# A change to a kernel

A Trainium2 kernel in raw Bass. Each change is traced through the code before it is run; then its result is given, and at the end why.

## The inputs

From the reference program:

~~~python
D_MODEL = 1024
BATCH = 1
SEQ = 512
DEPTH = 1
EPS = 1e-6
D_MIX = D_MODEL
GLA_HEADS = 4
GLA_DK = 64
GLA_DV = 128
GLA_WIDTH = GLA_HEADS * GLA_DV
GLA_QK_WIDTH = GLA_HEADS * GLA_DK
GLA_GATE_RANK = 16
GLA_GATE_NORMALIZER = 16.0
GLA_CHUNK = 64
SSD_HEADS = 8
SSD_HEAD_DIM = 64
SSD_WIDTH = SSD_HEADS * SSD_HEAD_DIM
SSD_GROUPS = 2
SSD_STATE = 64
SSD_CONV = 4
SSD_CHUNK = 128
SSD_BC_WIDTH = SSD_GROUPS * SSD_STATE
SSD_CONV_DIM = SSD_WIDTH + 2 * SSD_BC_WIDTH
IN_SIZES = (GLA_QK_WIDTH, GLA_QK_WIDTH, GLA_WIDTH, GLA_GATE_RANK, GLA_WIDTH,
            SSD_WIDTH, SSD_CONV_DIM, SSD_HEADS)
IN_TOTAL = (2 * GLA_QK_WIDTH + 2 * GLA_WIDTH + GLA_GATE_RANK
            + SSD_WIDTH + SSD_CONV_DIM + SSD_HEADS)
PEER_HEADS = 8
PEER_KEYS = 128
PEER_EXPERTS = PEER_KEYS * PEER_KEYS
PEER_TOPK = 16
PEER_DQ = 256
PEER_HALF = PEER_DQ // 2
PEER_BLOCK = 128
CHUNK = 64
D_CONV = 1024
CONV_WIDTH = 3
HEAD_DIM = 64
N_HEADS = 16
D_ATT = N_HEADS * HEAD_DIM
Q_BLOCK = 128
def setup_inputs(seed=0):
    out = dict(first_inputs(seed))
    for name, value in second_inputs(seed + 1).items():
        if name != "x":
            out[name + "_2"] = value
    return out
def setup_inputs(seed=0):
    import zlib
    import numpy as np
    out = dict(_drawn_inputs(seed))
    spreads = {}
    factors = {'conv_b_2': 4.179, 'norm_final_g_2': 2.887}
    for name, (base, spread) in spreads.items():
        noise = np.random.default_rng([zlib.crc32(name.encode()), seed]).standard_normal(out[name].shape)
        drawn = base * np.exp(spread * noise) if base else spread * noise
        out[name] = jnp.asarray(drawn.astype(out[name].dtype))
    for name, factor in factors.items():
        out[name] = (out[name] * factor).astype(out[name].dtype)
    return out
~~~

## The kernel

This version passes the check below. Parts that the changes do not touch are left out, as marked.

~~~python
from contextlib import ExitStack
import numpy as np
import concourse.bass as bass
from concourse import mybir
F32 = mybir.dt.float32
BF16 = mybir.dt.bfloat16
I32 = mybir.dt.int32
U32 = mybir.dt.uint32
ALU = mybir.AluOpType
ACT = mybir.ActivationFunctionType
AX_X = mybir.AxisListType.X
P = 128
T = 512
TB = T // P
D = 1024
KT = D // P
# ... lines 17 to 33 left out
NE = EG * EPG
CAP = 64
PASSES = T // CAP
CW = 2048
# ... lines 38 to 63 left out
C_QC = C_V2 + N_V2
C_AO = C_QC + N_QC
C_WO2 = C_AO + N_AO
C_MOE = C_WO2 + N_WO2
N_CHUNKS = C_MOE + N_MOE
_cols = {}
_at = 0
for _name, _n in (("gla_b", 2), ("gla_norm", 1), ("conv_w", 6 * SCONV), ("conv_b", 6),
                  ("dt_b", 1), ("a_log", 1), ("d_skip", SH), ("ssd_norm", 4),
                  ("conv_w2", KT * CONVW), ("conv_b2", KT), ("b_forget", 1)):
    _cols[_name] = _at
    _at += _n
N_COLS = _at
SM_IN, SM_F, SM_R = 40, 16, EG + NE
O_IN, O_F, O_R = 0, KT * SM_IN, KT * (SM_IN + SM_F)
N_SPLIT = KT * (SM_IN + SM_F + SM_R)
O_G2 = N_SPLIT
N_SMALL = N_SPLIT + GQK
DT0 = 32
# ... lines 83 to 88 stand in the diff
FIRST_TILE_AT = 43
GATE_ROW = T_SPREAD + P - GT
GATES = PK // 2 * P * 2 * GATE_ROW
ZERO_PARTS = 14
ZEROS = GATES // (P * TB * SLOTS * ZERO_PARTS)
assert GATES == ZEROS * P * TB * SLOTS * ZERO_PARTS
EARLIER = 1024.0
PERIOD = 14
SPREAD_FROM, SPREAD_PER_CHUNK = 16, 6
SAME = 6
def unit_of(n):
    if n < PH - EARLY:
        return EARLY + n
    b, h = divmod(n - (PH - EARLY), PERIOD)
    return PH * (b + 1) + h if b < TB - 1 and h < PH else None
def last_unit_at(b):
    return (PH - EARLY) + PERIOD * (b - 1) + PH - 1
SOFT_AT = {last_unit_at(b) + 2: b for b in range(1, TB)}
SOFT_END_AT = {last_unit_at(b) + 3: b for b in range(1, TB)}
# ... lines 108 to 119 left out
def build_program(nc, w_all, x_in, cols_in, small_in, rows_in, out):
    ctx = ExitStack()
    with ctx:
# ... lines 123 to 126 left out
        w_st = sb("w_st", [P, RING, CW])
        w_hi = sb("w_hi", [P, RING, CW], BF16)
        w_lo = sb("w_lo", [P, RING, CW], BF16)
        res = sb("res", [P, TB, D])
        a_hi = sb("a_hi", [P, KT, T], BF16)
        a_lo = sb("a_lo", [P, KT, T], BF16)
        xn = sb("xn", [P, TB, D])
# ... lines 134 to 146 left out
        iota_i = sb("iota_i", [P, P], I32)
# ... lines 148 to 151 left out
        arena = sb("arena", [P, ARENA])
        ps = ctx.enter_context(nc.psum_tensor("ps", [P, 8, 512], F32))
        def col(name, i=0, n=1):
            return cols[:, _cols[name] + i:_cols[name] + i + n]
        def view(at, *shape, dt=F32):
            n = int(np.prod(shape)) * (2 if dt == BF16 else 4) // 4
            assert at + n <= ARENA, (at, n)
            v = arena[:, at:at + n]
            if dt != F32:
                v = v.bitcast(dt)
            names = "abcd"[:len(shape)]
            return v.rearrange(f"p ({' '.join(names)}) -> p {' '.join(names)}",
                               **{c: s for c, s in zip(names, shape)}) if len(shape) > 1 else v
# ... lines 165 to 202 left out
        place = view(o, 2, SLOTS, dt=I32); o += 2 * SLOTS
# ... lines 204 to 208 left out
        v_rows = [view(12 * 1024 + n * D, D) for n in range(4)] + [xn[:, n, :] for n in range(4)]
# ... lines 210 to 235 left out
        v_idx = sb("v_idx", [P, SLOTS], I32)
        h_idx = sb("h_idx", [P, SLOTS], I32)
        gate_0 = sb("gate_0", [P, SLOTS])
        g_b16 = view(18 * 1024, P, dt=BF16)
        first_st = sb("first_st", [P, 2, 4])
        soft = sb("soft", [P, 2, TB * PH])
        iota_f = sb("iota_f", [P, P])
        iota_b = sb("iota_b", [P, P], BF16)
        tok_i = sb("tok_i", [P, TB], I32)
        tok_f = sb("tok_f", [P, TB])
        zero_i = sb("zero_i", [P, 2], I32)
# ... lines 247 to 253 left out
        v_s = view(8192, TB, D)
# ... lines 255 to 272 left out
        pk = view(0, TB, 2, D, dt=BF16)
        x_g = view(4096, 2, 2, D, dt=BF16)
        xeT = view(6144, 2, 2, KT, CAP, dt=BF16)
# ... lines 276 to 278 left out
        hidT = view(o, DE // P, 2, CAP, dt=BF16); o += DE // P * CAP
        y_st = view(o, 2, D); o += 2 * D
        assert o <= TB * D
        y_g = view(0, TB, 2, D)
        o = TB * 2 * D
# ... lines 284 to 295 left out
        r_exp = view(o, TB, EG + 1); o += TB * (EG + 1)
        g_sum = view(o, TB); o += TB
        w_den = view(o, TB); o += TB
        w_tok = view(o, 2, TB); o += 2 * TB
        e_one = view(o, 2, TB, NE); o += 2 * TB * NE
        e_any = view(o, TB, NE); o += TB * NE
        e_rank = view(o, 2, TB, NE); o += 2 * TB * NE
        rank_f = view(o, 2, TB); o += 2 * TB
        rank_u = view(o, 2, TB, dt=U32); o += 2 * TB
        blk_u = view(o, 2, 2, TB, dt=U32); o += 4 * TB
        blk_f = view(o, 2, 2, TB); o += 4 * TB
        e_blk = view(o, 2, TB); o += 2 * TB
        to_y = view(o, 2, TB, dt=I32); o += 2 * TB
        row_one = view(o, 2, TB, CAP); o += 2 * TB * CAP
        now = view(o, 1); o += 1
        tok_now = view(o, 2, TB); o += 2 * TB
        tok_e = view(o, 2, TB, NE); o += 2 * TB * NE
        n_rows = view(o, 1); o += 1
        n_rows_i = view(o, 1, dt=I32); o += 1
# ... lines 315 to 320 stand in the diff
        moe_st = ([w_st[:, s, :] for s in range(RING)] + [view(o + s * CW, CW) for s in range(ARENA_SLOTS)]
                  + [v[:, :, :].rearrange("p k t -> p (k t)").bitcast(F32) for v in (a_hi, a_lo)]
                  + [xn_flat[:, s * CW:(s + 1) * CW] for s in range(2)])
        x_dram = nc.dram_tensor("x_dram", (T, 2 * D), BF16, kind="Internal").ap()
        y_dram = nc.dram_tensor("y_dram", (PASSES * NE, CAP, D), F32, kind="Internal").ap()
        row = sb("row", [P, 2, D])
        n_max = sb("n_max", [P, 3])
        r_sum = sb("r_sum", [P, 4])
        r_inv = sb("r_inv", [P, 2])
        w_ld = [sem(f"w_ld{s}") for s in range(RING)]
        w_hi_done = sem("w_hi_done")
        w_lo_done = sem("w_lo_done")
        ft_done, ft_out = sem("ft_done"), sem("ft_out")
        tok_half, tok_done, tok_out = sem("tok_half"), sem("tok_done"), sem("tok_out")
        cols_ld, small_ld = sem("cols_ld"), sem("small_ld")
        x_ld = [sem(f"x_ld{tb}") for tb in range(TB)]
        small_hi_done, small_done = sem("small_hi_done"), sem("small_done")
        const_step, const_done = sem("const_step"), sem("const_done")
        res_done = sem("res_done")
# ... lines 340 to 349 left out
        gla_o, gla_oc, gla_od, gla_sd, gla_y = (sem(n) for n in ("gla_o", "gla_oc", "gla_od", "gla_sd", "gla_y"))
# ... lines 351 to 380 left out
        rt_tok, rt_sum, rt_row = sem("rt_tok"), sem("rt_sum"), sem("rt_row")
# ... lines 382 to 387 left out
        y_stored = [sem(f"y_stored{p}") for p in range(2)]
# ... lines 389 to 417 left out
        moe = lambda r, i, c: r * NE + 2 * i + c
# ... lines 419 to 422 left out
        def wait(eng, semaphore, count):
            if not isinstance(count, int) or count > 0:
                eng.wait_ge(semaphore, count)
        def every_expert(first, step, last, looped=NE - 2):
            def one_pass(eng, r):
                first(r)
                with eng.Fori(0, looped // 2) as i:
                    for c in (1, 2):
                        step(r, i, c)
                last(r)
            return one_pass
        def more_passes(eng, one_pass, gather=None):
            eng.wait_ge(rt_dest, 1)
            with eng.If(eng.value_load(n_rows_i[0:1, 0:1], min_val=0, max_val=T) > CAP):
                with eng.Fori(1, PASSES) as r:
                    one_pass(eng, r)
                if gather:
                    gather(PASSES)
            if gather:
                with eng.Else():
                    gather(1)
        def load_experts(eng, i, c):
            n = i * 8 + c
            eng.dma_start(ga_in[:, c % 2, :, :], act_dram[n].rearrange("p (j t) -> p j t", j=2)[:, :, P:T]).then_inc(h_ld[c % 2], 16)
            eng.dma_start(g_in[:, c % 2, :, :].rearrange("p j t -> p (j t)"), gate_rows[n]).then_inc(h_ld[c % 2], 16)
# ... lines 448 to 456 left out
        def _(sp):
            for tb in range(TB):
                sp.dma_start(res[:, tb, :], x_in[tb * P:(tb + 1) * P, :]).then_inc(x_ld[tb], 16)
            sp.dma_start(cols[:, :], cols_in).then_inc(cols_ld, 16)
            for n in range(RING):
                sp.dma_start(w_st[:, n, :], w_all[n]).then_inc(w_ld[n], 16)
                if n == 0:
                    sp.dma_start(small, small_in).then_inc(small_ld, 16)
            with sp.Fori(1, C_MOE // RING) as i:
                for s in range(RING):
                    sp.wait_ge(w_lo_done, i * RING + (s + 1 - RING))
                    sp.dma_start(w_st[:, s, :], w_all[i * RING + s]).then_inc(w_ld[s], 16)
            def load_again(r, i, s, throttled=True):
# ... lines 470 to 473 left out
                sp.dma_start(moe_st[s], w_all[C_MOE + i * MOE_RING + s]).then_inc(moe_ld[s // 2], 16)
            def one_pass(eng, r):
                rounds = PASS // MOE_RING
                for s in range(MOE_RING):
                    if s < RING:
                        sp.wait_ge(w_lo_done, C_MOE + r * PASS + (s + 1 - RING))
                    elif not isinstance(r, int):
                        sp.wait_ge(w_lo_done, C_MOE + r * PASS + (s + 1 - MOE_RING))
                    elif s < RING + ARENA_SLOTS:
                        sp.wait_ge(mix_lo, KT)
                    elif s < MOE_RING - 2:
                        sp.wait_ge(rt_mm, 1)
                    else:
                        sp.wait_ge(pk_lo, TB)
                    sp.dma_start(moe_st[s], w_all[C_MOE + s]).then_inc(moe_ld[s // 2], 16)
                    if s == RING + ARENA_SLOTS - 1:
                        for t in range(2):
                            load_again(r, 1, t, throttled=False)
                with sp.Fori(1, rounds - 1) as i:
                    for s in range(2, MOE_RING):
                        load_again(r, i, s)
                    for s in range(2):
                        load_again(r, i + 1, s)
                for s in range(2, MOE_RING):
                    load_again(r, rounds - 1, s)
            one_pass(sp, 0)
            more_passes(sp, one_pass)
# ... lines 501 to 505 left out
        def _(pool):
            def load_row(n):
                if n >= 2:
                    pool.wait_ge(row_used, n - 1)
                pool.dma_start(row[:, n % 2, :], rows_in[n].to_broadcast([P, D])).then_inc(row_ld[n % 2], 16)
# ... lines 511 to 518 left out
                               pattern=[[-1, P]], channel_multiplier=1)
            pool.affine_select(out=tri_le[:, :], in_=ones[:, :], compare_op=ALU.is_ge, fill=0.0, base=0,
                               pattern=[[1, P]], channel_multiplier=-1)
            pool.affine_select(out=tri_gt[:, :], in_=ones[:, :], compare_op=ALU.is_gt, fill=0.0, base=0,
                               pattern=[[-1, P]], channel_multiplier=1)
            pool.affine_select(out=neg_gt[:, :], in_=neg_gt[:, :], compare_op=ALU.is_ge, fill=NEG, base=0,
                               pattern=[[1, P]], channel_multiplier=-1)
            pool.memset(reset[:, :].rearrange("p (c i) -> p c i", i=GC)[:, :, 0:1], 0.0)
            pool.memset(xbc[:, :, 0:4], 0.0).then_inc(const_step, 1)
            pool.wait_ge(const_step, 2)
            pool.tensor_scalar(tri_neg[:, :], tri_le[:, :], -1.0, None, ALU.mult)
            pool.iota(iota_i[:, :], [[1, P]], base=0, channel_multiplier=0)
            pool.iota(tok_i[:, :], [[P, TB]], base=0, channel_multiplier=1)
            pool.memset(zero_i[:, :], 0)
            pool.tensor_copy(neg_gt_b[:, :], neg_gt[:, :])
            pool.tensor_copy(ident_b[:, :], ident[:, :]).then_inc(const_step, 1)
            pool.wait_ge(const_step, 3)
            pool.tensor_copy(iota_f[:, :], iota_i[:, :])
            pool.tensor_copy(tok_f[:, :], tok_i[:, :])
# ... lines 538 to 545 stand in the diff
            gate_cells = gate_dram.rearrange("(r o) -> r o", o=1)
            def spread(k):
                b, j = divmod(k, SLOTS)
                if j == 0:
                    pool.wait_ge(place_done, b + 1)
                pool.indirect_dma_start(gate_cells, bass.IndirectOffsetOnAxis(ap=place[:, b, j:j + 1], axis=0),
                                        shared[:, b, j:j + 1], None).then_inc(g_spread, 16)
            k = 0
            for n in range(N_U):
                store_activations(n)
                if n >= SPREAD_FROM:
                    for k in range(k, min(k + SPREAD_PER_CHUNK, 2 * SLOTS)):
                        spread(k)
                    k += 1
            acts = act_dram.rearrange("n p (t o) -> (n p t) o", o=1)
            values_in = w_all.rearrange("n p (j d) -> (n p j) d", j=2)
            def load_act(k):
                pool.indirect_dma_start(act_0[:, k:k + 1], None, acts,
                                        bass.IndirectOffsetOnAxis(ap=h_idx[:, k:k + 1], axis=0)).then_inc(act_ld[k // ROWS % 2], 16)
            def load_value(k):
                pool.indirect_dma_start(v_rows[k % ROWS], None, values_in,
                                        bass.IndirectOffsetOnAxis(ap=v_idx[:, k:k + 1], axis=0)).then_inc(row_in[k % ROWS], 16)
# ... lines 568 to 584 left out
            load_row(5)
            for tb in range(TB):
                pool.wait_ge(xn_done, 5 * TB + tb + 1)
                pool.tensor_copy(pk[:, tb, 0, :], xn[:, tb, :]).then_inc(pk_hi, 1)
                pool.wait_ge(pk_hi, tb + 1)
                pool.tensor_tensor(pk[:, tb, 1, :], xn[:, tb, :], pk[:, tb, 0, :], ALU.subtract).then_inc(pk_lo, 1)
                pool.wait_ge(pk_lo, tb + 1)
                pool.dma_start(x_dram[tb * P:(tb + 1) * P, :], pk[:, tb, :, :].rearrange("p a d -> p (a d)")).then_inc(x_st, 16)
            pool.wait_ge(x_st, 16 * TB)
            def gather(p, rows=idx):
                pool.indirect_dma_start(x_g[0:CAP, p, :, :].rearrange("p a d -> p (a d)"), None, x_dram,
                                        bass.IndirectOffsetOnAxis(ap=rows[0:CAP, p:p + 1], axis=0),
                                        bounds_check=T - 1, oob_is_err=False).then_inc(xe_ld[p], 16)
            def next_rows(i, c):
                pool.tensor_tensor(idx[0:CAP, c % 2:c % 2 + 1], row_i[0:CAP, bass.ds(2 * i + c, 1)], zero_i[0:CAP, 0:1], ALU.add)
            def gather_next(r, i, c):
                pool.wait_ge(xe_tp, 2 * moe(r, i, c) + 2)
                next_rows(i, c + 1)
# ... lines 603 to 610 stand in the diff
                if isinstance(r, int):
                    gather(0, row_i)
                    gather(1, row_i)
                else:
                    pool.tensor_tensor(idx[0:CAP, 0:2], row_i[0:CAP, 0:2], zero_i[0:CAP, :], ALU.add)
                    pool.drain()
                    gather(0)
                    gather(1)
                    pool.drain()
# ... lines 620 to 635 stand in the diff
                    for s in range(2):
                        pool.indirect_dma_start(y_g[:, tb, s, :], None, y_dram[0:passes * NE].rearrange("q r d -> (q r) d"),
                                                bass.IndirectOffsetOnAxis(ap=to_y[:, s, tb:tb + 1], axis=0)).then_inc(yg_ld[tb], 16)
            more_passes(pool, one_pass, gather_outputs)
        @block.tensor
        def _(pe):
            def chunk(n):
                pe.wait_ge(w_lo_done, n + 1)
            def mm3(dst, l_hi, l_lo, r_hi, r_lo, start, stop):
                pe.matmul(dst, l_hi, r_hi, start=start, stop=False)
                pe.matmul(dst, l_hi, r_lo, start=False, stop=False)
                return pe.matmul(dst, l_lo, r_hi, start=False, stop=stop)
            def feature_tile(f, n, half, r_hi, r_lo, bank=None, cols=slice(0, T), done=True):
                chunk(n)
                if bank is None and f >= 4:
                    pe.wait_ge(ft_out, f - 3)
                dst = ps[:, 4 + f % 4 if bank is None else bank, cols]
                for kt in range(KT):
                    w = slice(half * D + kt * P, half * D + (kt + 1) * P)
# ... lines 655 to 704 left out
            for m in range(2 * N_P1F):
                if m == 0:
                    for half in range(2):
                        pe.wait_ge(tp_lo, 4 * half + 4)
                        feature_tile(F_P1, C_P1F, 0, a_hi, a_lo, 4, slice(2 * half * P, 2 * (half + 1) * P), half == 1)
# ... lines 710 to 788 left out
            def turn_first_half(n):
                pe.wait_ge(gla_y, TB)
# ... lines 791 to 858 left out
            def query_part(m, blocks):
                first, end = blocks
                feature_tile(F_QUERY + m, C_QUERY + m // 2, m % 2, a_hi, a_lo, 4 + m % 4, slice(first * P, end * P), end == TB)
# ... lines 862 to 872 left out
            def scores(unit, h, rows):
                wait(pe, s_out, unit - 1)
                for half in range(2):
                    q = 2 * h + half
                    last = mm3(ps[:, 2 + h % 2, half * PK:(half + 1) * PK], q_hi[:, q, rows], q_lo[:, q, rows],
# ... lines 878 to 886 left out
            def expert_tile(n, t):
# ... lines 888 to 890 left out
                for kt in range(KT):
                    w = slice(t * D + kt * P, t * D + (kt + 1) * P)
# ... lines 893 to 928 left out
            def values_of(c, tb, done=None):
                rows = slice((tb - 1) * P, tb * P)
                for j in range(2):
                    for part in range(2):
                        w = slice(j * D + part * 512, j * D + (part + 1) * 512)
# ... lines 934 to 944 left out
            with pe.Fori(0, N_V // 4 - 1) as i:
# ... lines 946 to 959 left out
            def conv_part(m, blocks):
                first, end = blocks
                feature_tile(F_CONV + m, C_CONV + m // 2, m % 2, a_hi, a_lo, 4 + m % 4, slice(first * P, end * P), end == TB)
# ... lines 963 to 989 left out
            for half in range(2):
                feature_tile(F_QC + half, CHUNK_QK(0), half, a_hi, a_lo, bank=6 + half)
            pe.wait_ge(tok_out, TB * (G_V2 - 2 + 1))
            token_tiles(C_V2 + 2, 2, a_hi, a_lo)
            def tile_between(j, step):
                tile, kt = (step // KT if j + 1 < AH // 2 else 2 + step // KT), step % KT
                n, half = (CHUNK_QK(j + 1) if tile < 2 else CHUNK_CO(j)), tile % 2
                r_hi, r_lo = (c_hi, c_lo) if tile == 3 else (a_hi, a_lo)
                if kt == 0:
                    chunk(n)
                    if tile >= 2 and j + 1 < AH // 2:
                        pe.wait_ge(qk_out, 2 * (j + 1) + half + 1)
                    elif j:
                        pe.wait_ge(m1_done if half else sg_done, j)
                    if (j, tile) == (0, 3):
                        pe.wait_ge(cv_lo, KT)
                w = slice(half * D + kt * P, half * D + (kt + 1) * P)
                last = mm3(ps[:, 6 + half, :], w_hi[:, n % RING, w], w_lo[:, n % RING, w], r_hi[:, kt, :], r_lo[:, kt, :],
# ... lines 1008 to 1011 left out
            for u in range(len(UNITS) + 3):
                if u < len(UNITS):
# ... lines 1014 to 1028 left out
                    for step in range(steps):
                        tile_between(j, steps * (hh * TB + qb) + step)
# ... lines 1031 to 1092 left out
            def expert_rows(r, i, c):
                pe.wait_ge(xe_ld[c % 2], 16 * (pairs_of(r, i, c) + 1))
                wait(pe, xe_done, moe(r, i, c))
                for a in range(2):
                    for kt in range(KT):
                        last = pe.matmul(ps[:, 6 + a, kt * CAP:(kt + 1) * CAP], x_g[0:CAP, c % 2, a, kt * P:(kt + 1) * P],
                                         ident_b[0:CAP, 0:CAP], start=True, stop=True)
                    last.then_inc(xe_tp, 1)
            def expert_in(r, i, c, k, bank, within=None):
                for part in range(2):
                    chunk(C_MOE + r * PASS + 12 * i + (k + part))
                    for j in range(4):
                        kt, w = part * 4 + j, slice(j * DE, (j + 1) * DE)
                        if within and kt == KT // 2:
                            pe.wait_ge(hid_mul, moe(r, i, c))
                        last = mm3(ps[0:CAP, bank, :], xeT[:, c % 2, 0, kt, :], xeT[:, c % 2, 1, kt, :],
# ... lines 1109 to 1112 left out
            def expert_gate(r, i, c, within=None):
                wait(pe, sil_done, moe(r, i, c))
                pe.wait_ge(xe_done, moe(r, i, c) + 1)
                expert_in(r, i, c, 6 * c - 2 if c else 0, 0, within)
            def expert_up(r, i, c):
                wait(pe, hid_mul, moe(r, i, c))
                expert_in(r, i, c, 6 * c + 2, 1)
            def expert_hidden(r, i, c):
                for f in range(DE // P):
                    last = pe.transpose(ps[:, 4, f * CAP:(f + 1) * CAP], hid_f[0:CAP, f * P:(f + 1) * P], ident[0:CAP, 0:CAP])
                last.then_inc(hid_tp, 1)
            def down_both(k, part, j, half):
                f, w = part * 2 + j, slice(j * D + half * 512, j * D + (half + 1) * 512)
                return pe.matmul(ps[0:2 * CAP, 2 + half, :], hidT[:, f, :, :].rearrange("p a t -> p (a t)"),
                                 w_hi[:, (k + part) % RING, w], start=f == 0, stop=f == DE // P - 1)
            def down_rest(k, part, j, half):
                f, w = part * 2 + j, slice(j * D + half * 512, j * D + (half + 1) * 512)
                return pe.matmul(ps[0:CAP, 2 + half, :], hidT[:, f, 0, :], w_lo[:, (k + part) % RING, w], start=False, stop=False)
            def expert_down(r, i, c, k):
                pe.wait_ge(hid_lo, moe(r, i, c) + 1)
                pe.wait_ge(y_out, moe(r, i, c) + 1)
                for part in range(2):
                    chunk(C_MOE + r * PASS + 12 * i + (k + part))
                    for product in (down_both, down_rest) if part == 0 else (down_rest, down_both):
                        for j in range(2):
                            for half in range(2):
                                last = product(k, part, j, half)
                    last.then_inc(moe_mm, 1)
            def first(r):
                pe.wait_ge(rt_tok, r + 1)
                for n in range(2 * TB):
                    last = pe.matmul(ps[0:CAP, 5, 0:NE], row_one[:, n // TB, n % TB, :], tok_e[:, n // TB, n % TB, :], start=n == 0, stop=n == 2 * TB - 1)
                last.then_inc(rt_sum, 1)
                expert_rows(r, 0, 0)
                expert_gate(r, 0, 0)
                expert_rows(r, 0, 1)
                expert_up(r, 0, 0)
            def step(r, i, c, more=True):
                expert_gate(r, i, c, lambda: expert_hidden(r, i, c - 1))
                if more:
                    expert_rows(r, i, c + 1)
                expert_down(r, i, c - 1, 6 * c)
                expert_up(r, i, c)
            def last(r):
                step(r, 0, NE - 1, more=False)
                pe.wait_ge(hid_mul, moe(r, 0, NE - 1) + 1)
                pe.matmul(ps[:, 6, 0:CAP], ident_b[0:CAP, 0:P], ident_b[0:CAP, 0:CAP], start=True, stop=True)
                expert_hidden(r, 0, NE - 1)
                expert_down(r, 0, NE - 1, 6 * NE - 2)
            one_pass = every_expert(first, step, last)
            one_pass(pe, 0)
            more_passes(pe, one_pass)
        @block.scalar
        def _(act):
# ... lines 1167 to 1177 left out
            def norm(use, tb, ready, count, src=None):
# ... lines 1179 to 1181 left out
                act.activation(sd[:, tb:tb + 1], ss[:, tb:tb + 1], ACT.Sqrt, scale=1.0 / D, bias=eps[:, :]).then_inc(sd_done, 1)
# ... lines 1183 to 1258 left out
            for tb in range(TB):
                act.wait_ge(gla_o, tb + 1)
                if tb >= 2:
                    act.wait_ge(gla_y, tb - 1)
# ... lines 1263 to 1321 left out
            def gates_out(at):
                b, first = GATE_TILES[at]
                first -= 80 if b else first // 40 * 40
                if at == 11:
                    act.wait_ge(g_stored, 32)
                for bank in range(2):
                    act.wait_ge(g_done, 2 * at + bank + 5)
                    tok = slice(first + bank * 4, first + bank * 4 + 4)
                    act.activation(g_st[:, b, :, tok].rearrange("p k t -> p t k"),
                                   ps[:, 2 + 2 * (at % 2) + bank, :].rearrange("p (t k) -> p t k", t=4), ACT.Copy).then_inc(g_out, 1)
            def store_gates(tiles, first):
                act.wait_ge(g_out, 4 + 2 * tiles)
                by_pair = g_st[:, 0, :, 0:40].rearrange("p (n j) t -> p j n t", j=2)
                for j in range(2):
                    at = j * GATE_ROW + T_SPREAD + first
# ... lines 1337 to 1371 left out
            with act.Fori(0, N_V // 8 - 1) as i:
# ... lines 1373 to 1417 left out
            def copy_keys(j):
                act.wait_ge(ft_done, f_of(CHUNK_QK(j)) + 2)
                for hh in range(2):
                    for half in range(2):
                        last = act.activation(k_hi[half * ADH:(half + 1) * ADH, j % 2, hh, :], ps[hh * ADH:(hh + 1) * ADH, 7, :], ACT.Copy)
# ... lines 1423 to 1504 left out
            def rows_out(r, i, c):
                act.wait_ge(xe_tp, 2 * moe(r, i, c) + 6)
                act.activation(xeT[:, c % 2, :, :, :].rearrange("p a k t -> p a (k t)"), ps[:, 6:8, 0:KT * CAP], ACT.Copy).then_inc(xe_done, 1)
            def silu(r, i, c, k):
                wait(act, hid_mul, moe(r, i, c))
                act.wait_ge(moe_mm, r * PASS + 12 * i + (k + 2 + RING))
                act.activation(sil[0:CAP, :], ps[0:CAP, 0, :], ACT.Silu).then_inc(sil_done, 1)
            def hidden_hi(r, i, c):
                act.wait_ge(hid_tp, moe(r, i, c) + 1)
                act.activation(hidT[:, :, 0, :], ps[:, 4, 0:DE // P * CAP].rearrange("p (f t) -> p f t", t=CAP), ACT.Copy).then_inc(hid_hi, 1)
            def outputs(r, i, c, k):
                act.wait_ge(moe_mm, r * PASS + 12 * i + (k + 2 + RING))
                act.wait_ge(y_stored[c % 2], 16 * (pairs_of(r, i, c) + 1))
                act.activation(y_st[0:CAP, c % 2, :].rearrange("p (b n) -> p b n", b=2), ps[CAP:2 * CAP, 2:4, :], ACT.Copy).then_inc(y_low, 1)
            def first(r):
                if not isinstance(r, int):
                    for k in range(MOE_AHEAD):
                        hi_of(r, 0, k)
                rows_out(r, 0, 0)
                hi_of(r, 0, 4)
                silu(r, 0, 0, 0)
                rows_out(r, 0, 1)
                hi_of(r, 0, 5)
                hi_of(r, 0, 6)
            def step(r, i, c, more=True):
                k = 6 * c - 2
                hi_of(r, i, k + 3)
                hidden_hi(r, i, c - 1)
                hi_of(r, i, k + 4)
                silu(r, i, c, k)
                hi_of(r, i, k + 5)
                if more:
                    rows_out(r, i, c + 1)
                hi_of(r, i, k + 6)
                outputs(r, i, c - 1, k + 2)
                hi_of(r, i, k + 7)
                if more:
                    hi_of(r, i, k + 8)
            def last(r):
                step(r, 0, NE - 1, more=False)
                hidden_hi(r, 0, NE - 1)
                outputs(r, 0, NE - 1, PASS - 2)
            one_pass = every_expert(first, step, last)
# ... lines 1548 to 1550 left out
            one_pass(act, 0)
            more_passes(act, one_pass)
# ... lines 1553 to 1555 left out
        def _(dve):
# ... lines 1557 to 1593 left out
            for half in range(2):
                rows = slice(half * GC, (half + 1) * GC)
# ... lines 1596 to 1660 left out
            for tb in range(TB):
# ... lines 1662 to 1674 left out
                last.then_inc(gla_y, 1)
# ... lines 1676 to 1764 left out
            def block_slots(tb):
# ... lines 1766 to 1775 left out
                for a in range(2):
                    dve.tensor_tensor(pick[:, a, :, :], best_kb[:, a, :].unsqueeze(2).to_broadcast(wide),
                                      iota_b[:, 0:PTOP].unsqueeze(1).to_broadcast(wide), ALU.is_equal)
# ... lines 1779 to 1814 left out
            def share_start(b):
                slots_b = slice(b * SLOTS, (b + 1) * SLOTS)
                dve.scalar_tensor_tensor(expert, key1[:, slots_b], float(PK), key2[:, slots_b], ALU.mult, ALU.add)
                dve.tensor_copy(weight, score[:, slots_b])
                dve.drain()
            def share(b, h):
# ... lines 1821 to 1824 left out
                for j in range(h * PTOP, (h + 1) * PTOP):
                    if j % SAME == 0:
                        dve.drain()
                    dve.scalar_tensor_tensor(same[:, j % SAME, :], expert, expert[:, j:j + 1], weight, ALU.is_equal, ALU.mult,
# ... lines 1829 to 1836 left out
            def places(b):
                slots_b = slice(b * SLOTS, (b + 1) * SLOTS)
                first = (b - 1) * P
                halves_of(key1[:, slots_b])
                dve.scalar_tensor_tensor(key_row, k1_pair, float(PK), key2[:, slots_b], ALU.mult, ALU.add)
                dve.tensor_scalar(h_at, k1_odd, float(GATE_ROW), tok_f[:, 0:1], ALU.mult, ALU.add)
                dve.tensor_scalar(spare, iota_f[:, :], float(P), tok_f[:, 0:1], ALU.mult, ALU.add)
                dve.tensor_scalar(late, shared[:, b - 1, :], EARLIER / 2, None, ALU.is_ge)
                dve.drain()
                dve.scalar_tensor_tensor(g_at, key_row, float(2 * GATE_ROW), h_at, ALU.mult, ALU.add)
                dve.drain()
                dve.scalar_tensor_tensor(move, spare, float(GATES + (b - 1) * P * SLOTS - first), g_at, ALU.add, ALU.subtract)
# ... lines 1849 to 1851 left out
                dve.scalar_tensor_tensor(place[:, b - 1, :], move, float(first), g_at, ALU.add, ALU.add).then_inc(place_done, 1)
# ... lines 1853 to 1861 left out
            def rows_of_block_0():
                dve.tensor_copy(gate_0[:, :], score[:, 0:SLOTS])
                halves_of(key1[:, 0:SLOTS])
                dve.scalar_tensor_tensor(key_row, k1_pair, float(PK), key2[:, 0:SLOTS], ALU.mult, ALU.add)
                dve.drain()
                dve.scalar_tensor_tensor(v_at, key_row, 2.0, k1_odd, ALU.mult, ALU.add)
                dve.tensor_scalar(h_at, k1_odd, float(T), tok_f[:, 0:1], ALU.mult, ALU.add)
                dve.drain()
                dve.tensor_scalar(v_idx[:, :], v_at, float(C_V * 2 * P), None, ALU.add)
                dve.scalar_tensor_tensor(h_idx[:, :], key_row, float(2 * T), h_at, ALU.mult, ALU.add)
            def gate_one_hots(at):
                if at >= 2:
                    dve.wait_ge(g_done, 2 * at + 2)
                first = GATE_TILES[at][1]
                dve.tensor_tensor(oh_b[:, at % 2, :, :], iota_b[:, :].unsqueeze(1).to_broadcast([P, 8, PK]),
                                  slot_T[:, 1, first:first + 8].unsqueeze(2).to_broadcast([P, 8, PK]), ALU.is_equal)
                for k in range(first, first + 8):
                    for part in range(2):
                        last = dve.tensor_scalar(oh_a[:, at % 2, k - first, part, :], iota_b[:, :], slot_T[:, 0, k:k + 1],
                                                 slot_T[:, 2 + part, k:k + 1], ALU.is_equal, ALU.mult)
# ... lines 1882 to 1913 left out
            def products(i, c):
# ... lines 1915 to 1917 left out
                dve.tensor_tensor(h_f[:, c % 2, :, last_t], ga_in[:, c % 2, :, last_t], g_st[:, 1, bass.ds(16 * i + 2 * c, 2), :], ALU.mult).then_inc(h_mul, 1)
            def weigh(b, count, at):
                dve.wait_ge(act_ld[b], 16 * ROWS * count)
                at = bass.ds(at, ROWS)
# ... lines 1922 to 1943 left out
            with dve.Fori(1, N_V // 8 - 1) as i:
# ... lines 1945 to 2025 left out
            def low_keys(j):
                dve.wait_ge(qk_hi, 2 * j + 2)
                for hh in range(2):
                    rows = slice(hh * ADH, (hh + 1) * ADH)
                    for half in range(2):
                        last = dve.tensor_tensor(k_lo[half * ADH:(half + 1) * ADH, j % 2, hh, :], ps[rows, 7, :], k_hi[rows, j % 2, hh, :], ALU.subtract)
# ... lines 2032 to 2095 left out
                    s = slice(g * 512, (g + 1) * 512)
                    last = dve.tensor_tensor(res[:, tb, s], res[:, tb, s], ps[:, 4 * g + tb, :], ALU.add)
                    if g == 1:
                        last.then_inc(res_done, 1)
                        if tb == 0:
                            lo_of(0, 0, 1)
                        normalise(4, tb)
                        if tb:
                            transposed(5, blocks=[tb - 1])
            lo_of(0, 0, 2)
            transposed(5, blocks=[TB - 1])
            def rows_of_pass(r):
                if not isinstance(r, int):
                    dve.tensor_scalar(now, now, 1.0, None, ALU.add)
                    dve.drain()
                for s in range(2):
                    dve.scalar_tensor_tensor(tok_now[:, s, :], blk_f[:, 0, s, :], now, tok_1[:, :], ALU.is_equal, ALU.mult)
                dve.drain()
                dve.tensor_tensor(tok_e.rearrange("p s t e -> p (s t) e"), e_one.rearrange("p s t e -> p (s t) e"),
# ... lines 2115 to 2120 stand in the diff
            dve.tensor_copy(lr, ps[:, 2, 0:TB * SM_R].rearrange("p (t n) -> p t n", t=TB))
            dve.drain()
            dve.tensor_copy(lr_g[:, :, 0:EG], lr[:, :, 0:EG])
            dve.drain()
            for tb in range(TB):
                dve.max(g_max[:, tb, :], lr_g[:, tb, :])
            dve.drain()
            for tb in range(TB):
                dve.max_index(g_idx[:, tb, :], g_max[:, tb, :], lr_g[:, tb, :])
            dve.tensor_tensor(r_exp[:, :, 0:EG], lr[:, :, 0:EG], g_max[:, :, 0:1].to_broadcast([P, TB, EG]), ALU.subtract)
            dve.drain()
            dve.tensor_copy(g_num, g_idx[:, :, 0])
            dve.drain()
            dve.tensor_tensor(g_one, g_num.unsqueeze(2).to_broadcast([P, TB, EG]), iota_f[:, 0:EG].unsqueeze(1).to_broadcast([P, TB, EG]), ALU.is_equal)
            dve.drain()
            dve.tensor_tensor(le_all, lr[:, :, EG:].rearrange("p t (g e) -> p t g e", g=EG), g_one.unsqueeze(3).to_broadcast([P, TB, EG, EPG]), ALU.mult)
            dve.drain()
            dve.tensor_reduce(le_sel, le_all.rearrange("p t g e -> p t e g"), AX_X, ALU.add)
            dve.drain()
# ... lines 2140 to 2149 left out
            for s in range(2):
                dve.scalar_tensor_tensor(e_of[:, s, :], g_num, float(EPG), e_num[:, s, :], ALU.mult, ALU.add)
            dve.drain()
            for s in range(2):
                dve.tensor_tensor(e_one[:, s, :, :], e_of[:, s, :].unsqueeze(2).to_broadcast([P, TB, NE]),
                                  iota_f[:, 0:NE].unsqueeze(1).to_broadcast([P, TB, NE]), ALU.is_equal)
# ... lines 2156 to 2167 left out
            dve.tensor_scalar(blk_u[:, 0, :, :], rank_u, CAP.bit_length() - 1, None, ALU.logical_shift_right)
            dve.tensor_scalar(blk_u[:, 1, :, :], rank_u, CAP - 1, None, ALU.bitwise_and)
# ... lines 2170 to 2173 left out
            dve.tensor_tensor(row_one.rearrange("p s t c -> p (s t) c"), blk_f[:, 1, :, :].rearrange("p s t -> p (s t)").unsqueeze(2).to_broadcast([P, 2 * TB, CAP]),
                              iota_f[:, 0:CAP].unsqueeze(1).to_broadcast([P, 2 * TB, CAP]), ALU.is_equal)
            rows_of_pass(0)
            dve.scalar_tensor_tensor(e_blk, blk_f[:, 0, :, :], float(NE), e_of, ALU.mult, ALU.add)
            dve.drain()
            dve.scalar_tensor_tensor(to_y, e_blk, float(CAP), blk_f[:, 1, :, :], ALU.mult, ALU.add)
# ... lines 2180 to 2183 left out
            dve.wait_ge(rt_e, 1)
            dve.tensor_reduce(g_sum, r_exp[:, :, 0:EG], AX_X, ALU.add)
            dve.drain()
            dve.scalar_tensor_tensor(w_den, r_exp[:, :, EG], 1.0, g_sum, ALU.add, ALU.mult)
            dve.drain()
            dve.reciprocal(w_tok[:, 0, :], w_den)
            dve.drain()
            dve.tensor_tensor(w_tok[:, 1, :], w_tok[:, 0, :], r_exp[:, :, EG], ALU.mult)
            def outputs_add(r, i, c):
                dve.wait_ge(y_low, moe(r, i, c) + 1)
                y = y_st[0:CAP, c % 2, :].rearrange("p (b n) -> p b n", b=2)
                dve.tensor_tensor(y, ps[0:CAP, 2:4, :], y, ALU.add).then_inc(y_out, 1)
            def hidden(r, i, c, k):
                dve.wait_ge(sil_done, moe(r, i, c) + 1)
                dve.wait_ge(moe_mm, r * PASS + 12 * i + (k + 2 + RING))
                dve.tensor_tensor(hid_f[0:CAP, :], sil[0:CAP, :], ps[0:CAP, 1, :], ALU.mult).then_inc(hid_mul, 1)
            def hidden_lo(r, i, c):
                dve.wait_ge(hid_hi, moe(r, i, c) + 1)
                dve.tensor_tensor(hidT[:, :, 1, :], ps[:, 4, 0:DE // P * CAP].rearrange("p (f t) -> p f t", t=CAP), hidT[:, :, 0, :], ALU.subtract).then_inc(hid_lo, 1)
# ... lines 2203 to 2212 stand in the diff
                lo_of(r, 0, 4)
                lo_of(r, 0, 5)
                hidden(r, 0, 0, 2)
                lo_of(r, 0, 6)
            def step(r, i, c, more=True):
                k = 6 * c - 2
                hidden_lo(r, i, c - 1)
                lo_of(r, i, k + 3)
                lo_of(r, i, k + 4)
                lo_of(r, i, k + 5)
                lo_of(r, i, k + 6)
                outputs_add(r, i, c - 1)
                if more:
                    lo_of(r, i, k + 7)
                hidden(r, i, c, k + 4)
                lo_of(r, i, k + 8 if more else k + 7)
            def last(r):
                step(r, 0, NE - 1, more=False)
                hidden_lo(r, 0, NE - 1)
                outputs_add(r, 0, NE - 1)
            one_pass = every_expert(first, step, last)
            one_pass(dve, 0)
            more_passes(dve, one_pass)
# ... lines 2236 to 2245 left out
def _features(w):
    n = w.shape[1] // P
    return w.reshape(KT, P, n, P).transpose(2, 1, 0, 3).reshape(n, P, D)
def _pairs(tiles):
    n = tiles.shape[0] // 2
    return tiles.reshape(n, 2, P, -1).transpose(0, 2, 1, 3).reshape(n, P, CW)
def _tokens(w):
    n, k = w.shape[1] // 512, w.shape[0] // 512
    return w.reshape(k, 4, P, n, 512).transpose(3, 0, 2, 1, 4).reshape(n * k, P, CW)
def _column(v):
    return v.reshape(-1, P).T
def _rows(v, at=0):
# ... lines 2258 to 2260 left out
def lay_out(a):
    w_in = a["w_in"][0]
    ends = np.cumsum([GQK, GQK, GW, GRANK, GW, SW, XBC, SH])
    q, k, v, rank, gate, z, xbc, dt = np.split(w_in, ends[:-1], axis=1)
    f = np.float32
    w = np.empty((N_CHUNKS, P, CW), f)
    def put(at, n, chunks):
        assert chunks.shape == (n, P, CW), (at, n, chunks.shape)
# ... lines 2269 to 2273 left out
    put(C_KEYS, N_KEYS, a["peer_sub_keys"][0].reshape(2 * PH, PK, P).transpose(2, 0, 1).reshape(1, P, CW))
    put(C_U, N_U, _pairs(a["peer_u"][0].reshape(PK, PK, KT, P).transpose(0, 3, 2, 1).reshape(PK, P, D)))
    put(C_V, N_V, _pairs(a["peer_v"][0].reshape(PK, PK, D)))
    sizes = [D] * 6 + [AH, D, D]
    cb, cc, cu, q2, k2, v2, fl, gc, ga = np.split(a["w_in_2"], np.cumsum(sizes)[:-1], axis=1)
    mix = lambda *ws: _pairs(np.stack([_features(x) for x in ws], 1).reshape(-1, P, D))
# ... lines 2280 to 2285 left out
    gates = a["w_e_gate_2"].reshape(NE, 2, 4, P, DE).transpose(0, 1, 3, 2, 4).reshape(NE, 2, P, CW)
    ups = a["w_e_up_2"].reshape(NE, 2, 4, P, DE).transpose(0, 1, 3, 2, 4).reshape(NE, 2, P, CW)
    downs = a["w_e_down_2"].reshape(NE, 2, 2, P, D).transpose(0, 1, 3, 2, 4).reshape(NE, 2, P, CW)
# ... lines 2289 to 2295 left out
    router = np.concatenate([a["w_router_group_2"], a["w_router_expert_2"].transpose(1, 0, 2).reshape(D, NE)], 1)
# ... lines 2297 to 2307 left out
    return {
        "w_all": w, "x": np.ascontiguousarray(a["x"][0]), "cols": np.ascontiguousarray(table), "small": np.ascontiguousarray(small),
        "rows": np.stack([a["norm_mix_w"][0], a["norm_ffn_w"][0], a["norm_final_w"], a["norm_mix_g_2"], a["norm_ffn_g_2"], a["norm_final_g_2"]])[:, None],
    }
def kernel(**inputs):
# ... lines 2313 to 2317 left out
    out = nc.dram_tensor("out", (T, D), F32, kind="ExternalOutput").ap()
    build_program(nc, *args, out)
    r = run_bass_kernel_spmd(nc, [{"in_" + k: v for k, v in arrays.items()}], core_ids=[0])
    return r.results[0]["out"].reshape(1, T, D)
~~~

## The check

Each version is built for the chip and then run in the instruction-level simulator with its race detector on. The run must end, and the outputs must be finite and agree with the reference within bounds. A version can fail by a data race, a semaphore race, a deadlock, NaN or inf, wrong values, a read of memory that it has not written, or a refusal by the build. The simulator fills memory that was never written with NaN and refuses most reads of bytes that still belong to an earlier tile.

## Change 1, to the kernel above

~~~diff
--- before.py
+++ after.py
@@ -83,6 +83,7 @@
 EARLY = 6
 TD = T - P
 NO_ROW = 4096
+NO_CELL = 1 << 20
 T_SPREAD = 2 * P
 GT = 48
 GATE_TILES = [(0, t) for t in range(0, 40, 8)] + [(1, t) for t in range(80, P, 8)] + [(0, t) for t in range(40, 80, 8)]
@@ -315,6 +316,9 @@
         row_i = view(o, NE + 1, dt=I32); o += NE + 1
         row_n = view(o, NE); o += NE
         tok_1 = view(o, TB); o += TB
+        y_base = view(o, NE); o += NE
+        y_at = view(o, NE, dt=I32); o += NE
+        y_idx = view(o, 2, dt=I32); o += 2
         skip = view(o, 1); o += 1
         idx = view(o, 2, dt=I32); o += 2
         ARENA_SLOTS = 4
@@ -538,8 +542,12 @@
             pool.tensor_copy(iota_b[:, :], iota_i[:, :]).then_inc(const_done, 1)
             for n in range(1, 4):
                 load_row(n)
+            pool.wait_ge(gla_y, TB)
+            finite = w_all[0:NE * CAP * D // (P * CW)].rearrange("n p x -> (n p x)")
+            half = NE * CAP * D // 2
             for r in range(2):
-                pool.dma_start(first_st[:, r, :], cols_in[:, 0:4]).then_inc(y_stored[r], 16)
+                pool.dma_start(y_dram.rearrange("q r d -> (q r d)")[r * half:(r + 1) * half].rearrange("(n x) -> n x", x=D),
+                               finite[r * half:(r + 1) * half].rearrange("(n x) -> n x", x=D)).then_inc(y_stored[r], 16)
             def store_activations(n):
                 pool.wait_ge(u_out, 2 * n + 4)
                 pool.dma_start(act_dram[n], u_st[:, n % 2, :, :].rearrange("p j t -> p (j t)")).then_inc(u_stored[n % 2], 16)
@@ -603,8 +611,13 @@
                 gather(c % 2)
                 pool.drain()
             def store(r, i, c):
+                at = y_idx[0:CAP, c % 2:c % 2 + 1]
                 pool.wait_ge(y_out, moe(r, i, c) + 2)
-                pool.dma_start(y_dram[moe(r, i, c)], y_st[0:CAP, c % 2, :]).then_inc(y_stored[c % 2], 16)
+                pool.tensor_tensor(at, y_at[0:CAP, bass.ds(2 * i + c, 1)], zero_i[0:CAP, 0:1], ALU.add)
+                pool.drain()
+                pool.indirect_dma_start(y_dram.rearrange("q r d -> (q r) d"), bass.IndirectOffsetOnAxis(ap=at, axis=0),
+                                        y_st[0:CAP, c % 2, :], None, bounds_check=PASSES * NE * CAP - 1, oob_is_err=False).then_inc(y_stored[c % 2], 16)
+                pool.drain()
             pool.memset(row_i[:, NE:NE + 1], 0)
             def first(r):
                 pool.wait_ge(rt_row, r + 1)
@@ -620,16 +633,21 @@
                 next_rows(0, 2)
                 pool.drain()
                 gather_next(r, 0, 2)
+                gather_next(r, 0, 3)
             def step(r, i, c):
                 gather_next(r, i, c + 2)
-                store(r, i, c - 1)
+                store(r, i, c - 2)
             def last(r):
-                step(r, 0, NE - 3)
-                for e in range(NE - 3, NE):
+                for e in range(NE - 4, NE):
                     store(r, 0, e)
                 for p in range(2):
                     pool.wait_ge(y_stored[p], 16 * (pairs_of(r, 0, NE) + 1))
-            one_pass = every_expert(first, step, last, NE - 4)
+            def one_pass(eng, r):
+                first(r)
+                with pool.Fori(0, NE // 2 - 2) as i:
+                    for c in (2, 3):
+                        step(r, i, c)
+                last(r)
             one_pass(pool, 0)
             def gather_outputs(passes):
                 for tb in range(TB):
@@ -2115,6 +2133,7 @@
                                   tok_now.rearrange("p s t -> p (s t)").unsqueeze(2).to_broadcast([P, 2 * TB, NE]), ALU.mult).then_inc(rt_tok, 1)
             dve.memset(lr_g, LOWEST)
             dve.tensor_scalar(tok_1, tok_f[:, :], 1.0, None, ALU.add)
+            dve.tensor_scalar(y_base[0:CAP, :], iota_f[0:CAP, 0:NE], float(CAP), tok_f[0:CAP, 0:1], ALU.mult, ALU.add)
             dve.tensor_scalar(skip, tok_f[:, 0:1], 0.0, float(NO_ROW), ALU.is_gt, ALU.mult)
             dve.memset(row_n, 0.0)
             dve.wait_ge(rt_mm, 1)
@@ -2203,10 +2222,16 @@
             def first(r):
                 if not isinstance(r, int):
                     rows_of_pass(r)
+                    dve.tensor_scalar(y_base[0:CAP, :], y_base[0:CAP, :], float(NE * CAP), None, ALU.add)
                 dve.wait_ge(rt_sum, r + 1)
                 dve.tensor_scalar(row_n[0:CAP, 2:NE], ps[0:CAP, 5, 2:NE], 0.0, skip[0:CAP, :], ALU.is_equal, ALU.mult)
                 dve.drain()
-                dve.scalar_tensor_tensor(row_i[0:CAP, 0:NE], ps[0:CAP, 5, 0:NE], -1.0, row_n[0:CAP, :], ALU.add, ALU.max).then_inc(rt_row, 1)
+                dve.scalar_tensor_tensor(row_i[0:CAP, 0:NE], ps[0:CAP, 5, 0:NE], -1.0, row_n[0:CAP, :], ALU.add, ALU.max)
+                dve.tensor_scalar(row_n[0:CAP, :], ps[0:CAP, 5, 0:NE], 0.0, float(NO_CELL), ALU.is_equal, ALU.mult)
+                dve.drain()
+                dve.tensor_tensor(y_at[0:CAP, :], row_n[0:CAP, :], y_base[0:CAP, :], ALU.add)
+                dve.memset(row_n[0:CAP, 0:2], 0.0)
+                dve.drain().then_inc(rt_row, 1)
                 if not isinstance(r, int):
                     for k in range(MOE_AHEAD):
                         lo_of(r, 0, k)
~~~

### Trace

1. Hunks in order.
   - `NO_CELL = 1 << 20` is a new constant.
   - The arena gains `y_base` (NE fp32), `y_at` (NE int32) and `y_idx` (2 int32), and the later views shift by 2·NE+2 words.
   - The two `first_st` DMAs on Pool become a wait on `gla_y` and two DRAM copies into `y_dram`, each adding 16 to `y_stored[r]`.
   - `store` becomes an index copy, a drain, an indirect scatter and a drain.
   - Pool's schedule gets `gather_next(r, 0, 3)` in `first`, `store(r, i, c - 2)`, and a loop of NE/2-2 trips over c = 2, 3.
   - DVE initialises `y_base`.
   - DVE `first` advances `y_base`, fills `y_at`, resets `row_n[0:2]`, and moves the `rt_row` increment onto a drain.

2. Arena. `view` asserts `at + n <= ARENA`. ARENA and several views are left out, so the total cannot be formed. NE is also left out. Growth is a few hundred bytes per partition. The new names sit beside `tok_1` and `row_n`, and `y_base` is first written right after `tok_1`, so its lifetime begins where its neighbours' does.

3. Prefill shape. `finite` takes NE·64·1024/(128·2048) = NE/4 chunks, that is NE·CAP·D elements. The two halves cover `y_dram` planes 0..NE-1, which is pass 0 only. Both sides are contiguous rows of D floats in DRAM, a plain copy. The source is an input that `put` fills.

4. Does `pool.wait_ge(gla_y, TB)` lock Pool? `load_row(3)` just before waits `row_used >= 2`. Producers of `gla_y` are the DVE loop with `last.then_inc(gla_y, 1)`, four increments for TB = 4, in the GLA stage. Pool's later work there is `store_activations`, whose `u_out` belongs to the PEER stage after it. Nothing printed in GLA needs a later Pool instruction.

5. Is the prefill ordered before a scatter into the same rows?
   - Store 0 waits `y_out >= 2`. That follows `outputs_add(0)`, then `y_low`, then ACT's `y_stored[0] >= 16`, so half 0 has landed. Expert 0 writes only half 0.
   - Store 1 follows ACT's waits on both semaphores, and so do all later ones. Experts in half 1 therefore come after both copies.
   The chain rests on full counts of 16, which the Trainium skill's DMA page gives as the point where the data has landed.

6. Cell indices. `y_base = iota*CAP + tok_f[:,0]` is 64e+p. `to_y` is (block·NE + e)·64 + rank, which for pass 0 gives the same number. An occupied slot holds token+1 in PSUM, so `row_n` is 0 and `y_at` = 64e+p. An empty slot gets 2^20 + 64e+p, above PASSES·NE·CAP-1, and is skipped. All are below 2^24, so fp32 is exact before the int32 output. `y_base` grows by NE·CAP per pass, which matches `moe`.

7. DVE hazards in `first`. `row_i` reads `row_n`; then `row_n` is overwritten with no drain between. That is a read followed by a write on one strict FIFO engine with the same element order, so the later write trails the read. The value written is then drained before `y_at` reads it. Next, `y_at` reads `row_n` and the memset of columns 0:2 follows, again a write after a read. `y_base` in a later pass is written before a drain and read after it. Bank 5 is read once more, but PE rewrites it only after the next `rt_tok`, which DVE issues later. The final drain carries `rt_row`, so `row_i` and `y_at` are both complete.

8. Index tile. `y_idx[c%2]` is written on Pool, drained, used by the scatter, then drained again. This closes both the producer read and reuse two stores later. The integer add has int32 inputs and output. `y_st[c%2]` is overwritten by ACT only after `y_stored[c%2]` counts the previous store.

9. Loop counts. `first` gathers experts 0, 1, 2, 3. At i=0 the loop gathers 4, 5 and stores 0, 1. A middle trip i=1 gathers 6, 7 and stores 2, 3. At i=NE/2-3 it gathers NE-2, NE-1 and stores NE-6, NE-5. `last` stores NE-4..NE-1, so each expert appears once. The last `next_rows` reads column NE, which the memset fills. Each parity gets NE/2 scatters plus the prefill, which matches `16 * (pairs_of(r, 0, NE) + 1)`.

10. Does storing one expert later deadlock?
   - Gather e waits `xe_tp >= 2e+2`, that is PE's `expert_rows(e-2)` in PE step e-3.
   - PE's previous step needs the output of e-6, hence store e-8, issued after gather e-4.
   - ACT before that point needs store e-7, issued after gather e-3.
   - For store e-4, ACT needs store e-6, issued after gather e-2.
   Every requirement points backwards, so the cycle is absent.

11. Do the scatters conflict? Stores c and c+1 name disjoint planes. The `spread` scatters into `gate_cells` run on the Pool queue without waits on `g_spread` between them, to distinct cells. Skipped rows still have to count 16; `gather` relies on that with the same bounds arguments. An expert that is wholly empty skips all rows, a case `gather` avoids through partition 0; the Trainium skill does not say more.

12. Next pass: is `y_at` free? After `outputs_add(r, NE-1)` raises `y_out`, DVE may enter `first(r+1)` and rewrite `y_at`, waiting only on `rt_sum`. PE raises that from `rt_tok`. Pool's store NE-1 still has to read `y_at[:, NE-1]`, and no wait of DVE or PE depends on it. `row_i` is safe through `xe_ld`; `y_at` is not. This is a real race, but only if the branch `n_rows > CAP` is taken. Unfilled cells of passes 1..7 are never named by `to_y`.

13. Is that branch taken? 512 tokens with two experts each give 1024 rows. The branch costs seven further full passes over the expert weights, and the prefill covers only pass 0, so CAP looks sized for one pass on these inputs. NE is not printed, so this is not certain.

14. Weighing. With one pass every path closes: values, counts, prefill order and schedule. The riskiest new access is the scatter into `y_dram`, closed by ACT's wait on `y_stored[c % 2]`. The latent fault is the `y_at` overwrite between passes, which would show as a data race if any expert receives more than 64 tokens. The forecast is a pass, with that race as the main alternative.

Verdict before the run: it passes the check (chance of passing: 64 in 100).

### Result

The version failed with a data race.

~~~text
RaceCondition: Single-core race (core 0)
WRITE(arena) without proper synchronization with prior op READ(arena) which is DVE instruction #2408, but this WRITE is only synchronized with DVE instructions through #2407.
Prior Instruction I-19574 : DVE TensorScalarPtr out=[dt.int32@arena_set+10211:[[19712, 64], [1, 32]]] in=[dt.float32@ps_set+2560:[[4096, 64], [1, 32]], -1, dt.float32@arena_set+10244:[[19712, 64], [1, 32]]] op0=AluOpType.add reverse0=False op1=AluOpType.max reverse1=False apply_transpose=False is_tensor_scalar_addr=False is_scalar_tensor_tensor=True is_tensor_tensor_scan=False negate_second_output=False 
Current Instruction I-19575 : DVE TensorScalarPtr out=[dt.float32@arena_set+10244:[[19712, 64], [1, 32]]] in=[dt.float32@ps_set+2560:[[4096, 64], [1, 32]], 0, 1048576] op0=AluOpType.is_equal reverse0=False op1=AluOpType.mult reverse1=False apply_transpose=False is_tensor_scalar_addr=False is_scalar_tensor_tensor=False is_tensor_tensor_scan=False negate_second_output=False 
~~~

## Trying a fix

The READ is instruction #2408, the `scalar_tensor_tensor` into `row_i`; it reads 32 words of `row_n` at arena word 10244. The WRITE, I-19575, puts the `NO_CELL` product there. Only instructions through #2407 are ordered before it. Change 1 added this second use of `row_n` without a drain; step 7 of the trace took queue order as enough. The later memset of `row_n[0:CAP, 0:2]` has the same slip against the add into `y_at`. Both pairs need a drain, which adds no storage. Separately, step 12's cross-pass overwrite of `y_at` needs DVE to wait for the previous pass's scatters: one prefill increment plus its pairs on each `y_stored`, the count that ACT also uses.

~~~diff
--- before.py
+++ after.py
@@ -2223,4 +2223,6 @@
                 if not isinstance(r, int):
                     rows_of_pass(r)
+                    for p in range(2):
+                        dve.wait_ge(y_stored[p], 16 * (pairs_of(r, 0, p) + 1))
                     dve.tensor_scalar(y_base[0:CAP, :], y_base[0:CAP, :], float(NE * CAP), None, ALU.add)
                 dve.wait_ge(rt_sum, r + 1)
@@ -2228,7 +2230,9 @@
                 dve.drain()
                 dve.scalar_tensor_tensor(row_i[0:CAP, 0:NE], ps[0:CAP, 5, 0:NE], -1.0, row_n[0:CAP, :], ALU.add, ALU.max)
+                dve.drain()
                 dve.tensor_scalar(row_n[0:CAP, :], ps[0:CAP, 5, 0:NE], 0.0, float(NO_CELL), ALU.is_equal, ALU.mult)
                 dve.drain()
                 dve.tensor_tensor(y_at[0:CAP, :], row_n[0:CAP, :], y_base[0:CAP, :], ALU.add)
+                dve.drain()
                 dve.memset(row_n[0:CAP, 0:2], 0.0)
                 dve.drain().then_inc(rt_row, 1)
~~~

Each overwrite of `row_n` now follows a drain after its reader, and `y_at` is rewritten only after the earlier pass's scatters have finished. The new waits point backwards: those scatters need only earlier `y_out` increments, and later ones follow DVE's own work. No space is added. The remaining risk is a fault that the early stop hid, such as the scatter's skipped rows or its order after the prefill. A pass is the likelier outcome. Chance of passing: 77 in 100.

The patched version passed the check.

The check passes with both drains and the cross-pass wait; no hunk ran alone, and the patched version was not run on a chip. The first drain cures the reported conflict; the second covers the `memset` pair, which no run reported. The wait's count rests on the left-out `pairs_of`. It gives up overlap between DVE's next pass and Pool's last scatters, and asks more than the index copy's read needs. "need only earlier `y_out` increments" is false: `gather_next`, ahead in Pool's queue, waits on `xe_tp`. PE makes those increments before DVE's last `outputs_add` of the pass, so the new wait still points backwards.

## Why change 1 failed

The deciding rule comes from the message: this race detector gives adjacent DVE instructions no credit from program order, even for a write after a read. In `first`, the kernel before the change had one `row_n` write, then a drain, then the read, with no overwrite directly behind it.

A second fault, between engines, stands by the printed lines but no run reported it: DVE must not rewrite `y_at` for the next pass before Pool's last index copy has read it, and `rt_sum` does not order the two.

Chip harm from the first pair is unclear. The Trainium skill's VectorE page measures stale reads after writes and says a next op that is not held starts earlier; no run here shows harm from a write after a read at equal addresses.

The trace in hindsight. Step 7 closed the pair with "one strict FIFO engine with the same element order". That assumed queue order counts as synchronisation for a write after a read, and no line supplies it. The same step waved through the `memset` after the `y_at` read for the same reason.

Step 13 left NE open; the message's 32-column operands show NE = 32.

Step 12's fault needs the `> CAP` branch. Step 14 made that race the main alternative, so its kind of failure matched the result but its cause did not. Its "With one pass every path closes" is false, because the reported pair already stands in `first(0)`.

To carry over. When a change reuses a scratch view inside a run of raw DVE instructions, look for a drain or a semaphore wait between each read and the following overwrite, because this race detector does not accept queue order for it.
